# A change to a kernel

A Trainium2 kernel in raw Bass. Each change is traced through the code before it is run; then its result is given, and at the end why.

## The inputs

From the reference program:

~~~python
D_MODEL = 1024
BATCH = 1
SEQ = 256
DEPTH = 2
GRID_W = 64
CTX_LEN = 256
D_FF = ((8 * D_MODEL // 3 + 255) // 256) * 256
HALF_STEP = 0.5
N_MOD = 9
RMS_EPS = 1e-6
NEG_INF = -1e30
CONV_CH = D_MODEL // 4
CONV_K = 3
POOL_CH = D_MODEL // 4
POOL_WINDOWS = (2, 4, 8, 16)
POOL_GROUP = POOL_CH // 4
NA_HEAD_DIM = 64
NA_CH = D_MODEL // 2
NA_HEADS = NA_CH // NA_HEAD_DIM
NA_KH_MAX = 8
NA_KW = 16
NA_QC = 16
NA_KB = NA_QC + NA_KW - 1
D_MIX = CONV_CH + POOL_CH + NA_CH
OFF_B = CONV_CH
OFF_C = 2 * CONV_CH
OFF_P = 3 * CONV_CH
OFF_Q = 3 * CONV_CH + POOL_CH
OFF_K = OFF_Q + NA_CH
OFF_V = OFF_K + NA_CH
D_IN = OFF_V + NA_CH
HEAD_DIM = 64
SWA_Q_HEADS = 8
SWA_KV_HEADS = 2
SWA_WINDOW = 128
SB_HEADS = 8
SB_Q_BLOCK = 128
MOBA_HEADS = 8
MOBA_BLOCK = 256
MOBA_TOPK = 3
MOBA_Q_CHUNK = 16
BRANCH_WIDTH = 512
N_BRANCHES = 3
D_FF_2 = 2816
CONV_WIDTH = 3
ROPE_THETA = 10000.0
D_IN_2 = sum(IN_SIZES)
_drawn_inputs = setup_inputs
def setup_inputs(seed=0):
    out = dict(first_inputs(seed))
    for name, value in second_inputs(seed + 1).items():
        if name != "x":
            out[name + "_2"] = value
    return out
def setup_inputs(seed=0):
    import zlib
    import numpy as np
    out = dict(_drawn_inputs(seed))
    spreads = {}
    factors = {'b_mod': 2.696,
     'norm_g': 3.592,
     'rpb': 8.0,
     'norm_mix_2': 3.762,
     'sinks_2': 7.261,
     'norm_ffn_2': 2.798,
     'conv_b_2': 5.707,
     'norm_final_2': 2.822}
    for name, (base, spread) in spreads.items():
        noise = np.random.default_rng([zlib.crc32(name.encode()), seed]).standard_normal(out[name].shape)
        drawn = base * np.exp(spread * noise) if base else spread * noise
        out[name] = __import__('jax').numpy.asarray(drawn.astype(out[name].dtype))
    for name, factor in factors.items():
        out[name] = (out[name] * factor).astype(out[name].dtype)
    return out
~~~

## The kernel

This version passes the check below. Parts that the changes do not touch are left out, as marked.

~~~python
import concourse.bass as bass
from concourse import mybir
from contextlib import ExitStack
import numpy as np
F32 = mybir.dt.float32
F32R = mybir.dt.float32r
ALU = mybir.AluOpType
ACT = mybir.ActivationFunctionType
AX = mybir.AxisListType
P = 128
D = 1024
KD = D // P
S = 256
DEPTH = 2
DFF = 2816
FT = DFF // P
# ... lines 17 to 22 left out
N_QKV = 30
N_GATE = 24
# ... lines 25 to 38 left out
def constant_table():
    parts = {}
    row = np.arange(P)
    parts["ident"] = np.eye(P)
# ... lines 43 to 69 left out
    at, cols = 0, {}
    for name, a in parts.items():
        cols[name] = (at, at + a.shape[1])
        at += a.shape[1]
    return np.concatenate([a.astype(np.float32) for a in parts.values()], 1), cols
CONSTS, CONST_COLS = constant_table()
FIRST_COLS = CONST_COLS["ident"][1]
class Phase:
    def __init__(self, kind, n, k, width, source, start, **more):
        self.kind, self.n, self.k, self.width, self.source, self.start = kind, n, k, width, source, start
        self.more = more
        self.quads = more.get("quads") is not None
        self.lead = more.get("quads") or 0
        self.stride = 4
def build_program(nc, x, c, ctx, c_ctx, w_mod, b_mod, norm_g, ffn_w_in, ffn_w_out, w_in, conv_w, pool_w,
                  pool_scale, rpb, w_out, final_g, norm_mix_2, w_in_2, b_gate_2, sinks_2, w_branch_2,
                  w_out_2, norm_ffn_2, w_up_2, conv_w_2, conv_b_2, w_down_2, norm_final_2, consts, out):
    K = 1024
    base = 17 * K
    region = {}
    at = base
    for name, size in (("x", 16 * K), ("h", 32 * K), ("g", 40 * K), ("raw", 16 * K), ("hi", 16 * K), ("lo", 16 * K),
                       ("mod", 16 * K), ("bias", 12 * K), ("vt", 9 * K + 256), ("scr", 16 * K)):
        region[name] = at
        at += size
    top = [at]
# ... lines 96 to 101 left out
    X = fixed("X", [P, KD, 512], F32, region["x"])
# ... lines 103 to 106 left out
    U = fixed("U", [P, N_IN, 512], F32, region["g"])
# ... lines 108 to 114 left out
    bias_t = fixed("bias_t", [P, 8, 6, 64], F32, region["bias"])
# ... lines 116 to 119 left out
    piece_home = [region["g"] + 24 * K, region["g"] + 32 * K, region["vt"], region["mod"] + 8 * K, region["scr"], region["bias"]]
# ... lines 121 to 131 left out
    spread_copy = fixed("spread_copy", [P, S], F32, region["bias"] + 10 * K)
# ... lines 133 to 141 left out
    probs = fixed("probs", [P, 2, 2, 512], F32, region["scr"])
    probs_t = fixed("probs_t", [P, 2, 2, 512], F32, region["scr"] + 8 * K)
# ... lines 144 to 151 left out
    k_swap = fixed("k_swap", [P, S], F32, region["bias"] + 8 * K)
    rope_t = fixed("rope_t", [P, 2, S], F32, region["bias"] + 9 * K)
# ... lines 154 to 161 left out
    neg_max = small("neg_max", [P, 16])
# ... lines 163 to 206 left out
        a, b = CONST_COLS[name]
        return const[:, a:b]
    ident, rot, tri = table("ident"), table("rot"), table("tri")
    psum = nc.alloc_psum_tensor("psum", [P, 8, 512], F32)
    bank = [psum[:, b, :] for b in range(8)]
    STAT = bank[4]
# ... lines 213 to 218 stand in the diff
    s_ident = sem("s_ident")
    s_tables = sem("s_tables")
    s_rows_first = sem("s_rows_first")
    s_rows = sem("s_rows")
    s_rows_late = sem("s_rows_late")
    s_tok = [sem(f"s_tok{tb}") for tb in range(4)]
# ... lines 225 to 276 left out
    mix_pe = sem("mix_pe")
# ... lines 278 to 284 left out
    max_done = sem("max_done")
    sink_neg = sem("sink_neg")
    sink_ready = sem("sink_ready")
    exp_done = sem("exp_done")
# ... lines 289 to 291 left out
    pt_copy = sem("pt_copy")
    pv_done = sem("pv_done")
# ... lines 294 to 303 left out
    mix_pool = sem("mix_pool")
# ... lines 305 to 325 left out
    def gemm(kind, n, k, width, source, **more):
# ... lines 327 to 336 left out
        ph.two = width == S and (kind == "glu" or kind == "residual" and more.get("moving") == "g" and not more["stats"])
        ph.p0, ph.c0 = parts[0], copies[0]
# ... lines 339 to 342 left out
        before = [p for what, p in plan if what == "gemm"][-1:]
# ... lines 344 to 351 left out
        if plan and plan[-1][0] == "norm" and plan[-1][1].get("halves"):
            ph.more["halved"] = nm = plan[-1][1]
            nm["next"] = ph
        moving = more.get("moving", "h")
# ... lines 356 to 373 left out
    def norm(kind, **more):
# ... lines 375 to 377 left out
        halves = more.get("halves", False)
# ... lines 379 to 423 left out
    def ffn(width, w1, w2, seg, stats, conv_layer=None, quads_at={}, then_read={}):
        for third, tiles in enumerate(THIRDS):
            gemm("glu" if conv_layer is None else "conv_glu", 2 * tiles, KD, width,
                 pair_source(w1, third), pair=True, layer=conv_layer, third=third, quads=quads_at.get(("glu", third)))
            for read in then_read.get(third, ()):
                plan.append(("mod_read", read))
            gemm("residual", KD, tiles, width, plain_source(w2, 0, third * 8, tiles), seg=seg,
                 stats=stats and third == 2, moving="g", norm_next=n_norm[0], hidden_end=hidden[0],
                 quads=quads_at.get(("residual", third)))
# ... lines 433 to 479 left out
        ffn(S, w_up_2[layer], w_down_2[layer], None, True, conv_layer=layer)
# ... lines 481 to 483 left out
    counts = dict(job=0, masked=0, swa=0, inv=0, pv=0, out=0, vt=0, misc=0, sb=0, rope=0, bias=0)
    all_jobs = []
    def value_step(j, region):
        counts["pv"] += 1
        j["pv"], j["region"], j["out_free"] = counts["pv"], region, counts["out"]
# ... lines 489 to 491 left out
    def new_job(what, pair, qt, layer):
# ... lines 493 to 498 left out
        return dict(n=n, what=what, pair=pair, qt=qt, layer=layer, c0=4 * (n % 4), masked=counts["masked"],
                    swa=counts["swa"], inv=counts["inv"], first=False)
    def add_job(at, j, start, weights, turn, values):
        at(start, "scores", j)
        at(start + weights, "weights", j)
        at(start + turn, "turn", j)
        at(start + values, "values", j)
        if j["what"] != "near" or j["qt"] == 1:
            at(start + values, "out", j)
    IN_TICK = ("values", "sb_values", "weights", "turn", "scores", "sb_scores", "sb_log", "sb_remain", "out", "sb_out",
               "rope_add", "swap", "rope", "turn_v", "bias", "conv_in", "conv_out", "sigmoid", "unit")
    def ordered(ticks):
        return [item for tick in sorted(ticks) for item in sorted(ticks[tick], key=lambda item: IN_TICK.index(item[0]))]
    def block1_items(at_):
        two, layer = at_["streams"] == 2, at_["layer"]
        ticks = {}
        def at(tick, what, arg):
# ... lines 516 to 518 left out
        for q in range(at_["fill"].n):
            parts = at_["fill"].more["widths"][q] // S
            for part in range(parts):
                at(tick, "unit", (q, part, parts))
# ... lines 523 to 525 left out
        for j in range(6):
            at(j // 3, "bias", j)
        for j in range(4):
            at(3 + 2 * j, "turn_v", j)
        jobs = []
        for pair in range(4):
            if two:
                jobs.append(new_job("ctx", pair, 0, layer))
# ... lines 534 to 540 stand in the diff
        items = ordered(ticks)
        last_turn = max(i for i, item in enumerate(items) if item[0] == "turn")
        last_value = max(i for i, item in enumerate(items) if item[0] == "values")
        tail = items[last_turn + 1:last_value]
        steps = [("mix_step", k) for k in Y_ORDER]
        items = items[:last_turn] + [("conv_in", None), ("conv_out", None)] + steps[0:1] + [items[last_turn]] + steps[1:2] + \
            [("pooled", None)] + tail + items[last_value:] + steps[2:]
        at_["jobs"] = jobs
        return items
    def block2_items(at_):
        layer = at_["layer"]
        ticks = {}
        def at(tick, what, arg):
            ticks.setdefault(tick, []).append((what, arg))
        for q in range(at_["fill"].n):
            at(q, "unit", (q, 0, 1))
        for tick, tiles in ((0, (4,)), (1, (0, 1)), (2, (2, 3)), (17, (18, 19)), (20, (22, 23)), (24, (20, 21)), (26, (24, 25))):
            r = dict(tiles=tiles, r=counts["rope"])
            counts["rope"] += 1
            at(tick, "rope", r)
            at(tick + 1, "rope_add", r)
        at(1, "swap", None)
        for tick, j in ((4, 0), (12, 1), (14, 2), (25, 3), (28, 4)):
            at(tick, "turn_v", j)
        jobs = [new_job("swa", pair, 0, layer) for pair in range(4)]
        for m, j in enumerate(jobs):
            add_job(at, j, SWA_FIRST + 2 * m, 1, 3, 4)
        sb = []
        for pair in range(4):
# ... lines 570 to 572 left out
            at(12 + pair, "sb_scores", z)
            at(16 + pair // 2, "sb_log", z)
            at(19 + pair, "sb_remain", z)
            at(21 + pair, "sb_values", z)
            at(21 + pair, "sb_out", z)
        moba = [new_job("moba", pair, 0, layer) for pair in range(4)]
        for m, j in enumerate(moba):
            j["first"] = m == 0
            add_job(at, j, 25 + 4 * m, 2, 3, 4)
        for i, tick in enumerate((42, 44, 48)):
            at(tick, "sigmoid", i)
        at_["jobs"], at_["sb"] = jobs + moba, sb
# ... lines 585 to 587 left out
    for kind, ph in plan:
        if kind != "attend":
            continue
        ph["bias0"] = counts["bias"]
        if ph["block"] == 1:
            counts["bias"] += 6
# ... lines 594 to 598 left out
        ph["pv0"] = counts["pv"]
# ... lines 600 to 618 left out
            elif what == "rope":
                ph["misc_at"]["r", arg["r"]] = counts["misc"]
                for tile in arg["tiles"]:
                    ph["rope_at"][tile] = arg["r"] + 1
                counts["misc"] += 1
        assert done == sorted(done) and seen == sorted(seen)
# ... lines 625 to 630 stand in the diff
                z["log0"] = 3 * ph["sb"][0]["n"]
                z["turned"] = ph["jobs"][2 if z["first"] else 3]["n"] + 1
                z["free_z"] = ph["jobs"][3 if z["pair"] == 3 else 2]["pv"]
                z["free_scores"] = ph["jobs"][3]["n"] + 1
            ph["jobs"][4]["free_z"] = ph["sb"][3]["pv"]
        if ph["block"] == 1:
            ph["pair_out"] = {j["pair"]: j["out"] for j in ph["jobs"] if j["what"] == "near" and j["qt"] == 1}
            for j in ph["jobs"]:
                j["pair_scores"] = 1 + max(i["n"] for i in ph["jobs"] if i["pair"] == j["pair"])
# ... lines 640 to 694 left out
    def stat_width(nm):
        return 512 if nm["kind"] == "double" else nm.get("width", S)
    def moving_wait(ph, k):
        m = ph.more.get("moving", "h")
# ... lines 699 to 712 left out
    def at_least(eng, semaphore, value):
        if isinstance(value, int) and value <= 0:
            return
        eng.wait_ge(semaphore, value)
    def phase_steps(ph):
        return ph.n // ph.stride, ph.n % ph.stride
    def moving_of(ph):
        m = ph.more.get("moving", "h")
        if ph.kind in ("glu",) or (m == "h" and ph.more.get("dst") == "U"):
# ... lines 722 to 732 left out
    def _(sp):
# ... lines 734 to 737 left out
        def sp_tokens():
# ... lines 739 to 742 left out
            for j in range(START_QUADS):
                for p in (2 * j, 2 * j + 1):
                    at_least(sp, quad_pe, p - 5)
# ... lines 746 to 750 left out
        def load(ph, i, u):
# ... lines 752 to 754 left out
            kk, cc = weights.shape[1], weights.shape[2]
            at_least(sp, lo_done, t - 3)
            sp.dma_start(raw[:, slot, 0:kk * cc].rearrange("p (k c) -> p k c", c=cc), weights).then_inc(raw_in[slot], 16)
# ... lines 758 to 793 left out
    def _(act):
        def split_ahead(ph, u, i):
# ... lines 796 to 800 left out
            at_least(act, acc_done, t - 3)
            act.activation(w_hi[:, slot, :], raw[:, slot, :], ACT.Copy).then_inc(hi_done, 1)
# ... lines 803 to 809 left out
        def act_tokens():
            act.activation(warm[:, 0:1], eps[:, 0:1], ACT.Sqrt)
            for tb in range(4):
                act.wait_ge(s_tok[tb], 16)
                at_least(act, tok_sq, tb)
                act.activation(sq[:, :, :].rearrange("p a t -> p (a t)"), tokens_in[:, tb, :], ACT.Square,
                               accum_out=row_sum[:, tb:tb + 1]).then_inc(stat_done if tb == 3 else tok_sq, 1)
        def first_split(t):
# ... lines 818 to 820 left out
            at_least(act, slot_free, t - 3)
            act.activation(w_hi[:, t % SLOTS, :], raw[:, t % SLOTS, :], ACT.Copy).then_inc(hi_done, 1)
# ... lines 823 to 833 left out
        def square_half(nm, s, k):
# ... lines 835 to 840 left out
            act.activation(sq[:, k % 2, s * S:s * S + S], X[:, k, s * S:s * S + S], ACT.Square).then_inc(sq_done, 1)
# ... lines 842 to 845 left out
        def high_half(nm, s, k):
            seg = nm["seg"]
            act.wait_ge(n_mul, nm["a0"] + KD * s + k + 1)
            act.activation(H_hi[:, k, s * S:s * S + S], nm["tile"][:, k, :], ACT.Identity,
                           bias=modv[:, seg, 0, k, s:s + 1]).then_inc(h_hi_done, 1)
# ... lines 851 to 874 left out
        def act_gemm(ph):
            k = ph.kind
            squares = k == "residual" and ph.more["stats"]
            def square_after(f):
# ... lines 879 to 881 left out
                if "ends" in ph.more:
                    square(ph.more["norm_next"], f, src)
                    act.activation(T2[:, f, :], src, ACT.Copy, scale=vec("norm_final", f)).then_inc(final_gain, 1)
                    return
                square(ph.more["norm_next"], f, src, vec("final_g", f) if nm and nm["kind"] == "double" else None)
                if nm:
                    if nm["kind"] == "double":
                        act.wait_ge(gain_done, 1)
                    act.activation(XG_hi[:, f, :], src, ACT.Copy, scale=gain_of(nm, f)).then_inc(xg_hi, 1)
# ... lines 891 to 893 left out
            def step(i, first, last, n_units=ph.stride):
                for u in range(n_units):
# ... lines 896 to 905 left out
                    if k == "glu" and ph.two:
# ... lines 907 to 912 left out
                        if u < 2:
                            at_least(act, acc_free, step_end - ph.stride - 2 + 2 * u)
                        else:
                            at_least(act, g_lo_done, ph.g0 + 2 * i + u - 3)
                        act.activation(dst, bank[b][:, S:2 * S], ACT.Copy).then_inc(part_copied, 1)
                        for e in ((0, 1) if u == 3 else ()):
                            act.wait_ge(acc_free, step_end + 2 * e - 2)
                            act.activation(G_hi[:, 2 * i + e, 0:S], g32[:, e, 0:S], ACT.Copy).then_inc(g_hi_done, 1)
                    elif k == "glu":
                        step_end = ph.start + ph.stride * (i + 1)
                        if v < 2:
                            act.wait_ge(acc_done, t + 1)
                            at_least(act, acc_free, step_end - ph.stride - 2 + 2 * v)
                            act.activation(sil[:, v, 0:width], bank[b][:, 0:width], ACT.Silu).then_inc(silu_done, 1)
                        else:
                            act.wait_ge(acc_free, step_end + 2 * (v - 3))
                            act.activation(G_hi[:, 2 * i + v - 2, 0:width], g32[:, v - 2, 0:width],
                                           ACT.Copy).then_inc(g_hi_done, 1)
                    elif k == "conv_glu":
# ... lines 932 to 944 left out
                        if u < 2:
                            at_least(act, g_mul_done, g - GLU_TILES - 1)
                            dst = sil
                        else:
                            at_least(act, g_lo_done, g - 1)
                            dst = g32
                        act.activation(dst[:, u % 2, 0:S], bank[b][:, 0:S], ACT.Identity,
                                       scale=vec("conv_w_2", (layer * 3 + 2) * 2 * FT + f),
                                       bias=vec("conv_b_2", layer * 2 * FT + f)).then_inc(conv0_done, 1)
                    elif k == "branch" and i == 2 and u > 0:
                        merged_hi(u - 1)
            def merged_hi(u):
                act.wait_ge(merge_step, ph.merge0 + 4 + u + 1)
                for e in range(2):
                    ins = act.activation(H2_hi[:, 2 * u + e, :], merged[:, 2 * u + e, :], ACT.Copy)
# ... lines 960 to 977 left out
        def hidden_hi(ph, i, e):
            act.wait_ge(g_mul_done, ph.gm0 + 2 * i + e + 1)
            act.activation(G2_hi[:, 2 * i + e, :], g32[:, e, 0:S], ACT.Copy).then_inc(g_hi_done, 1)
# ... lines 981 to 983 left out
        def act_norm_stats(nm):
            r, width = nm["r"], nm.get("width", S)
            if nm.get("halves"):
                root_half(nm, 1)
                return
            if nm["kind"] == "first":
                act.wait_ge(tok_sq, 3)
                act.wait_ge(stat_done, 1)
                act.activation(rstd_tok[:, 0:4], row_sum[:, 0:4], ACT.Sqrt, scale=1.0 / D, bias=eps[:, 0:1]).then_inc(rms_done, 1)
# ... lines 993 to 998 left out
            ins = act.activation(rstd_tok[:, 0:width // P], stat_of(nm)[:, 0:width // P], ACT.Sqrt, scale=1.0 / D, bias=eps[:, 0:1])
            if nm["kind"] == "double":
                ins = act.activation(rstd_tok[:, 2:4], rstd_tok[:, 2:4], ACT.Sqrt, scale=1.0 / D, bias=eps2[:, 0:1])
            ins.then_inc(rms_done, 1)
        def act_norm(nm):
            r, width = nm["r"], nm.get("width", S)
            if nm["kind"] == "final":
                act.wait_ge(rstd_done, nm["root0"] + 1)
                for fh in range(2):
                    act.wait_ge(final_t, 2)
                    act.activation(tokens_out[:, 1, fh * 512:fh * 512 + 512], bank[6 + fh][:, :], ACT.Copy,
                                   scale=rstd_tok[:, 1:2]).then_inc(final_copy_act, 1)
                return
            if nm.get("halves"):
# ... lines 1013 to 1017 left out
            if nm["kind"] == "first":
                for k in range(KD):
# ... lines 1020 to 1022 left out
                    act.activation(H_hi[:, k, :], T1[:, k, :], ACT.Copy).then_inc(h_hi_done, 1)
# ... lines 1024 to 1026 left out
            elif nm["kind"] == "mod":
                seg = nm["seg"]
                for k in range(KD):
                    act.wait_ge(n_mul, nm["a0"] + k + 1)
                    act.activation(H_hi[:, k, 0:S], T1[:, k, 0:S], ACT.Identity, bias=modv[:, seg, 0, k, 0:1]) \
                       .then_inc(h_hi_done, 1)
            elif nm["kind"] in ("plain", "double"):
                for k in range(KD):
                    act.wait_ge(n_mul, nm["a0"] + k + 1)
                    act.activation(H2_hi[:, k, :], T2[:, k, :], ACT.Copy).then_inc(h_hi_done, 1)
                    if k == 2 and nm["next"].kind == "store":
                        split_ahead(nm["next"], 1, 0)
        def act_conv(mx):
            layer, w = mx["layer"], mx["streams"] * S
            act.wait_ge(mix_dve, mx["dve0"] + 1)
            for j in range(2):
                act.activation(U[:, 4 + j, 0:w], U[:, j, 0:w], ACT.Copy,
                               scale=vec("conv_w", (layer * 3 + 1) * 2 + j)).then_inc(mix_act, 1)
        def act_pooled(mx):
            layer = mx["layer"]
            for s in range(mx["streams"]):
                act.wait_ge(mix_pe, mx["pe0"] + 2 * s + 2)
                for j in range(2):
                    act.activation(U[:, 6 + j, s * S:s * S + S], bank[4 + s][:, j * S:j * S + S], ACT.Copy,
                                   scale=vec("pool_scale", layer * 2 + j)).then_inc(mix_act, 1)
        def act_unit(at_, q, part, parts, split=True):
# ... lines 1053 to 1055 left out
            if part == parts - 1:
# ... lines 1057 to 1062 left out
                if at_["block"] == 1:
                    act.activation(U[:, f, 0:width], src, ACT.Copy).then_inc(acc_free, 1)
                elif f < N_QKV:
                    act.activation(U2[:, f, :], src, ACT.Copy).then_inc(acc_free, 1)
                else:
                    act.activation(gates[:, f - N_QKV, :], src, ACT.Identity,
                                   bias=vec("b_gate", at_["layer"] * N_GATE + f - N_QKV)).then_inc(acc_free, 1)
        def act_scores(j):
            n, c0, what = j["n"], j["c0"], j["what"]
            act.wait_ge(max_done, n + 1)
            at_least(act, pt_done, n - 1)
            if j["first"]:
                act.wait_ge(pv_done, j["free_z"])
            if what == "near":
                cols = [(0, 512, 0)]
            elif what == "ctx":
                cols = [(0, S, 0), (S, 512, 1)]
            else:
                cols = [(0, P, 0), (P, 384, 1)]
# ... lines 1082 to 1088 stand in the diff
                ins = act.activation(sink_e[:, c0:c0 + 4], sink_e[:, c0:c0 + 4], ACT.Exp)
            ins.then_inc(exp_done, 1)
        def act_turn(j):
            n = j["n"]
# ... lines 1093 to 1099 stand in the diff
            act.activation(sb_e[j][:, :, :], sb_z[:, j, :, :], ACT.Abs).then_inc(sb_log, 1)
            act.wait_ge(sb_log, z["log0"] + 2 * j + 1)
            act.activation(sb_e[j][:, :, :], sb_e[j][:, :, :], ACT.Exp, scale=-1.0).then_inc(sb_log, 1)
        def act_sb_log(z):
            j = z["pair"]
            act.wait_ge(sb_log, z["log0"] + 8 + j)
            act.activation(sb_e[j][:, :, :], sb_e[j][:, :, :], ACT.Ln, bias=ones[:, 0:1]).then_inc(sb_log, 1)
        def act_sb_remain(z):
            z_ = sb_z[:, z["pair"], :, :]
            act.wait_ge(sb_diff, z["n"] + 1)
            act.activation(z_, z_, ACT.Exp).then_inc(sb_weight, 1)
# ... lines 1111 to 1114 left out
        def act_attend(at_):
            split, turned = set(), set()
            for what, arg in at_["items"]:
                if what == "unit":
                    act_unit(at_, *arg, split=arg[0] not in split)
                elif what == "scores":
# ... lines 1121 to 1124 left out
                    if arg["what"] == "swa" and arg["pair"] > 0:
                        last = at_["jobs"][arg["pair"] - 1]
# ... lines 1127 to 1156 left out
    def _(dve):
# ... lines 1158 to 1169 left out
        def dve_tokens():
            for q in range(8):
                tb, h = q // 2, q % 2
                dve.wait_ge(init_t, q + 2)
                dve.tensor_copy(X[:, 4 * h:4 * h + 4, tb * P:tb * P + P], bank[q % 4].rearrange("p (f t) -> p f t", t=P)) \
# ... lines 1175 to 1183 left out
        def piece_rows(p):
            a = p % 2
            dve.wait_ge(quad_pe, p + 1)
            at_least(dve, quad_turned, p - 1)
            dve.tensor_copy(mod_rows[:, 2 * P * a:2 * P * a + 2 * P], bank[5 + a][:, 0:2 * P]).then_inc(quad_rows, 1)
        def piece_sums(p):
# ... lines 1190 to 1192 left out
            dve.tensor_reduce(modv[:, 0, 1 - a, 2 * j:2 * j + 2, :], src, AX.X, ALU.add).then_inc(quad_summed, 1)
        def quad_products(q, u):
            n = 16 * (q - START_QUADS)
            for k in (2 * u, 2 * u + 1):
                if k % 4 == 0:
                    dve.wait_ge(quad_in[k // 4], 16 * (q - START_QUADS + 1))
                if k == 0:
                    at_least(dve, quad_folded, 3 * (q - START_QUADS) - 2)
# ... lines 1201 to 1209 left out
        def quad_reduce(q):
            n = q - START_QUADS
            dve.wait_ge(quad_step, 16 * n + 16)
            dve.tensor_reduce(quad_cols[:, 0, :], quad_acc[:, :, :].rearrange("p s (b c) -> p (s b) c", c=32), AX.X, ALU.add,
# ... lines 1214 to 1252 left out
        def first_norm(nm):
            def spread_pair(j):
                for k in (2 * j, 2 * j + 1):
                    dve.tensor_tensor(T1[:, k, :], X[:, k, :], STAT[:, :], ALU.mult).then_inc(n_mul, 1)
# ... lines 1257 to 1386 left out
        def dve_gemm(ph):
# ... lines 1388 to 1397 left out
            def step(i, first, last, n_units=ph.stride):
# ... lines 1399 to 1401 left out
                for u in range(n_units):
# ... lines 1403 to 1414 left out
                    if k == "glu" and ph.two:
                        dst = (sil if v < 2 else g32)[:, v % 2, 0:S]
                        dve.wait_ge(part_copied, ph.c0 + 4 * i + v + 1)
# ... lines 1418 to 1450 left out
                    elif k == "residual":
# ... lines 1452 to 1456 left out
                        elif ph.two:
                            dve.scalar_tensor_tensor(X[:, f, 0:S], bank[b][:, S:2 * S], modv[:, ph.more["seg"], 2, f, 0:1],
                                                     X[:, f, 0:S], ALU.mult, ALU.add).then_inc(parts_added, 1)
# ... lines 1460 to 1462 left out
                        else:
                            for s in range(width // S):
                                cols = slice(s * S, s * S + S)
                                ins = dve.scalar_tensor_tensor(X[:, f, cols], bank[b][:, cols],
                                                               modv[:, ph.more["seg"], 2, f, s:s + 1], X[:, f, cols],
# ... lines 1468 to 1471 left out
                    elif k == "store" and first and ph.more.get("scale_first"):
# ... lines 1473 to 1512 left out
        def dve_norm_stats(nm):
            r, width = nm["r"], stat_width(nm)
            if nm.get("halves"):
# ... lines 1516 to 1530 left out
            for tb in range(width // P):
                ins = dve.tensor_scalar(rstd_diag[:, tb, :], ident, rstd_tok[:, tb:tb + 1], None, ALU.mult)
            ins.then_inc(diag_done, 1)
        def dve_norm(nm):
            width, kind = nm.get("width", S), nm["kind"]
            if nm.get("halves"):
# ... lines 1537 to 1557 left out
            if kind == "mod":
                dve.wait_ge(mod_ready, 2 * nm["seg"] + 1)
                seg = nm["seg"]
                for k in range(KD + 2):
                    if k < KD:
                        dve.scalar_tensor_tensor(T1[:, k, 0:S], X[:, k, 0:S], modv[:, seg, 1, k, 0:1], STAT[:, 0:S],
# ... lines 1564 to 1568 left out
            else:
                dve.tensor_copy(spread_copy[:, :], spread_of(nm)).then_inc(rs_copied, 1)
                for k in range(KD):
# ... lines 1572 to 1579 left out
                    src = X[:, k, 0:S] if kind == "double" else X2[:, k, :]
                    dve.scalar_tensor_tensor(T2[:, k, :], src, gain_of(nm, k), spread_of(nm), ALU.mult, ALU.mult).then_inc(n_mul, 1)
        def dve_renorm():
            for k in range(KD):
                dve.scalar_tensor_tensor(X2[:, k, :], X[:, k, 0:S], vec("final_g", k), STAT[:, 0:S],
# ... lines 1585 to 1629 left out
        def dve_rope(at_, r):
# ... lines 1631 to 1633 left out
            at_least(dve, rope_dve, r["r"])
# ... lines 1635 to 1647 left out
                dve.tensor_scalar(sink[:, :], sink[:, :], -1.0, None, ALU.mult).then_inc(sink_neg, 1)
                dve.wait_ge(sink_neg, 1)
        def dve_scores(at_, j):
            n, c0, what, pair = j["n"], j["c0"], j["what"], j["pair"]
            dve.wait_ge(sc_done, n + 1)
            if what == "near":
# ... lines 1654 to 1667 stand in the diff
                dve.scalar_tensor_tensor(score2[:, :, 0:384], score2[:, :, 0:384], SCALE, mask, ALU.mult, ALU.add) \
                   .then_inc(mask_done, 1)
                dve.wait_ge(mask_done, j["masked"])
                dve.tensor_reduce(neg_max[:, c0:c0 + 2], score2[:, :, 0:P], AX.X, ALU.max, negate=True)
                ins = dve.tensor_reduce(neg_max[:, c0 + 2:c0 + 4], score2[:, :, P:384], AX.X, ALU.max, negate=True)
                if what == "swa":
# ... lines 1674 to 1676 left out
                    m = neg_max[:, c0:c0 + 4].rearrange("p (s e) -> p s e", e=2)
                    sunk = sink[:, h:h + 2].unsqueeze(1).to_broadcast([P, 2, 2])
                    dve.tensor_tensor(m, m, sunk, ALU.min).then_inc(max_done, 1)
                    dve.wait_ge(max_done, n + 1)
                    dve.tensor_tensor(sink_e[:, c0:c0 + 4].rearrange("p (s e) -> p s e", e=2), m, sunk, ALU.subtract) \
                       .then_inc(sink_ready, 1)
                else:
                    ins.then_inc(max_done, 1)
        def dve_weights(j):
            n, c0, what = j["n"], j["c0"], j["what"]
            ns = 2 if what == "near" else 4
            dve.wait_ge(exp_done, n + 1)
            if what == "swa":
                dve.tensor_tensor(row_sum[:, c0:c0 + 4], row_sum[:, c0:c0 + 4], sink_e[:, c0:c0 + 4], ALU.add) \
                   .then_inc(inv_step, 1)
                dve.wait_ge(inv_step, j["inv"] - 1)
            dve.reciprocal(row_inv[:, c0:c0 + ns], row_sum[:, c0:c0 + ns]).then_inc(inv_step, 1)
# ... lines 1694 to 1700 left out
            for a, b, si in cols:
                for e in range(2):
                    c = c0 + (2 * e + si if what == "ctx" else 2 * si + e)
                    ins = dve.tensor_scalar(probs[:, n % 2, e, a:b], probs[:, n % 2, e, a:b], row_inv[:, c:c + 1], None, ALU.mult)
            ins.then_inc(p_ready, 1)
        def dve_split_out(j, hi, lo):
            src = out_cols(j)
            dve.wait_ge(pv_done, j["pv"])
# ... lines 1709 to 1715 left out
        def dve_sb_scores(z):
# ... lines 1717 to 1721 left out
            dve.scalar_tensor_tensor(sb_z[:, z["pair"], :, :], score2[:, :, 0:384], SCALE, mask, ALU.mult, ALU.add) \
# ... lines 1723 to 1728 left out
        def dve_sb_remain(z):
            z_ = sb_z[:, z["pair"], :, :]
            dve.wait_ge(sb_remain, z["n"] + 1)
            dve.tensor_tensor(z_, z_, turn2[:, :, 0:384], ALU.subtract).then_inc(sb_diff, 1)
        def dve_sb_out(z):
            dve_split_out(z, O_hi[:, 4 + z["pair"], :], O_lo[:, 4 + z["pair"], :])
        def dve_attend(at_):
            for what, arg in at_["items"]:
# ... lines 1737 to 1748 left out
                elif what == "bias":
# ... lines 1750 to 1789 left out
    def _(pool):
# ... lines 1791 to 1810 left out
        def square_sum(r, width):
            nm = norms[r]
            at_least(pool, stat_done, nm["set0"])
# ... lines 1814 to 1819 left out
        def square_sum_halves(nm):
            at_least(pool, stat_done, nm["set0"])
# ... lines 1822 to 1833 left out
        def pool_gemm(ph):
# ... lines 1835 to 1844 left out
            elif k == "residual" and ph.more["stats"]:
                nm = ph.more.get("raw_split")
# ... lines 1847 to 1897 left out
        for kind, ph in plan:
# ... lines 1899 to 1904 left out
            elif kind == "attend":
                if ph["block"] == 1:
                    if ph["layer"] + 1 < DEPTH:
                        pool.wait_ge(max_done, ph["jobs"][-1]["n"] + 1)
# ... lines 1909 to 1916 left out
    def _(pe):
        def pe_vectors(tile):
            pe.transpose(bank[6 + tile][:, 0:P], rows_in[:, tile, :], ident).then_inc(init_t, 1)
# ... lines 1920 to 2017 left out
        def residual_halves(ph):
            nm, kk = ph.more["halves"], ph.k
# ... lines 2020 to 2102 left out
        def raw_units(ph, n, nm):
            kk = ph.k
# ... lines 2105 to 2117 left out
            for k in range(kk - 2, kk):
                pe.wait_ge(xg_lo, nm["x0"] + k + 1)
                for v in range(n):
                    ins = raw_product(v, k)
                    if k == kk - 1:
                        ins.then_inc(acc_done, 1)
        def pe_gemm(ph):
            width, kk = ph.width, ph.k
            m = ph.more.get("moving", "h")
            if ph.kind == "branch":
                pe.wait_ge(o_done, ph.more["outs"])
            def step(i, first, last, n_units=ph.stride):
                raw = ph.more.get("raw_first") if first or ph.kind == "store" else None
# ... lines 2131 to 2136 left out
                for u in range(n_units):
# ... lines 2138 to 2142 left out
                    if "ends" in ph.more:
                        for f in FINAL_TURNS.get(4 * i + u, ()):
# ... lines 2145 to 2148 left out
                    if joint and u == 0:
                        if m == "g":
# ... lines 2151 to 2153 left out
                            order = [(v, k) for v in range(joint) for k in range(kk - 2)] + \
                                    [(v, k) for k in range(kk - 2, kk) for v in range(joint)]
                        else:
                            at_least(pe, acc_free, ph.start - (1 if m == "merged" else 0))
                            order = [(v, k) for k in range(kk) for v in range(joint)]
                        for v, k in order:
# ... lines 2160 to 2169 left out
                            else:
                                pe.matmul(o, wh, xh[:, k, 0:width], start=k == 0, stop=False)
                                pe.matmul(o, wl, xh[:, k, 0:width], start=False, stop=False)
                                ins = pe.matmul(o, wh, xl[:, k, 0:width], start=False, stop=k == kk - 1)
                            if k == kk - 1:
# ... lines 2175 to 2189 left out
                    at_least(pe, acc_free, value)
                    if ph.kind == "branch":
                        for half in range(2):
                            for k in range(kk):
# ... lines 2194 to 2198 left out
                                ins = pe.matmul(o, wh, xl[:, 4 * i + k, :], start=False, stop=k == kk - 1)
                    elif m == "y":
                        for k in range(kk):
                            ins = y_product(ph, bank[b], b_w, k, k == 0, k == kk - 1)
                    else:
                        for k in range(kk):
# ... lines 2205 to 2213 left out
                            ins = pe.matmul(o, wh, xl[:, k, 0:width], start=False, stop=k == kk - 1)
# ... lines 2215 to 2262 left out
        def final_turn(f):
# ... lines 2264 to 2266 left out
            for tb in range(2):
                ins = pe.transpose(bank[4 + 2 * tb + f // 4][:, f % 4 * P:f % 4 * P + P], T2[:, f, tb * P:tb * P + P], ident)
            if f >= KD - 2:
                ins.then_inc(final_t, 1)
        def spare(n):
            for _ in range(n):
                pe.matmul(bank[7][:, 0:S], ident, const[:, 0:S], start=True, stop=True)
# ... lines 2274 to 2286 left out
        def pe_norm_stats(nm):
            if "next" not in nm:
# ... lines 2289 to 2294 left out
                if nm["kind"] == "first":
                    pe.wait_ge(c_ready, 1)
                    piece_products(0)
                    pe.matmul(bank[4][:, 0:S], ident, const[:, 0:FIRST_COLS].unsqueeze(1).to_broadcast([P, 2, P]), start=True, stop=True)
                    piece_products(1)
                else:
                    pe_stats(nm)
                pe_spread(nm)
        def pe_pooled(at_):
# ... lines 2304 to 2309 stand in the diff
                    pe.matmul(bank[4 + s][:, j * S:j * S + S], pool_bd[:, j, :], pool_c[:, s, j, :], start=True, stop=True) \
                      .then_inc(mix_pe, 1)
        def pe_mix_step(at_, k):
            ph, mx = at_["after"], at_["mixed"]
            if k >= 4:
                pe.wait_ge(o_done, at_["pair_out"][k - 4])
# ... lines 2316 to 2347 left out
        def pe_turn_v(at_, j):
# ... lines 2349 to 2351 left out
            at_least(pe, misc_read, at_["misc_at"]["v", j])
            col = 0
            for tile in tiles:
                for tb in range(4 if at_["block"] == 1 else 2):
                    ins = pe.transpose(MISC[:, col:col + P], src[:, tile, tb * P:tb * P + P], ident)
                    col += P
            ins.then_inc(vt_t, 1)
        def pe_rope(at_, r):
            w, t0 = len(r["tiles"]), r["tiles"][0]
            pe.wait_ge(acc_free, max(stored(at_, r["tiles"][-1]), at_["fill"].start))
            at_least(pe, misc_read, at_["misc_at"]["r", r["r"]])
# ... lines 2363 to 2369 stand in the diff
                pe.wait_ge(rope_dve, max(at_["rope_at"][pair], at_["rope_at"][4]))
                pe.wait_ge(k_swap_done, j["layer"] + 1)
            else:
                pe.wait_ge(rope_dve, max(at_["rope_at"][18 + pair], at_["rope_at"][22 + pair]))
            if what == "near":
                segs = [(j["qt"] * P, 0, 512, 0)]
# ... lines 2376 to 2379 left out
            for q0, a, b, k0 in segs:
                for e in range(2):
                    rows_ = slice(HD * e, HD * e + HD)
                    if at_["block"] == 1:
                        q, kk = U[rows_, 8 + pair, q0:q0 + P], U[rows_, 12 + pair, k0:k0 + b - a]
                    elif what == "swa":
                        q = U2[rows_, pair, q0:q0 + P]
# ... lines 2387 to 2398 stand in the diff
                cols = [0, S, P, S + P]
            else:
# ... lines 2401 to 2407 stand in the diff
            pe.wait_ge(pt_copy, n + 1)
            at_least(pe, o_done, j["out_free"])
            o = out_cols(j)
            if what == "near":
                q = j["qt"] * P
                steps = [(pair * 512 + kb * P, kb * P, kb * P + P, q, q + P) for kb in range(4)]
# ... lines 2414 to 2423 left out
            for i, (v0, a, b, q0, q1) in enumerate(steps):
                for e in range(2):
                    v = v0 + HD * (pair // 2 if what == "swa" else e)
                    ins = pe.matmul(o[HD * e:HD * e + HD, q0:q1], vt[:, v:v + HD], probs_t[:, n % 2, e, a:b],
                                    start=i == 0, stop=i == len(steps) - 1)
            ins.then_inc(pv_done, 1)
        def pe_sb_scores(at_, z):
            j = z["pair"]
            pe.wait_ge(acc_free, max(stored(at_, 6 + j), stored(at_, 10 + j)))
            if z["first"]:
                pe.wait_ge(exp_done, z["free_scores"])
            else:
                pe.wait_ge(sb_scaled, z["n"])
            for a, b, k0, q0 in ((0, S, 0, 0), (S, 384, P, P)):
                for e in range(2):
                    rows_ = slice(HD * e, HD * e + HD)
                    ins = pe.matmul(score2[:, e, a:b], U2[rows_, 10 + j, k0:k0 + P], U2[rows_, 6 + j, q0:q0 + b - a],
                                    start=True, stop=True)
            ins.then_inc(sb_scores, 1)
        def pe_sb_remain(at_, z):
            pe.wait_ge(sb_soft, z["n"] + 1)
            if z["first"]:
                pe.wait_ge(pt_copy, z["free_scores"])
            else:
                pe.wait_ge(sb_diff, z["n"])
            for e in range(2):
                x_ = sb_e[z["pair"]][:, e, :]
                pe.matmul(turn2[:, e, 0:S], tri, x_[:, 0:S], start=True, stop=False)
                pe.matmul(turn2[:, e, P:S], ones[:, :], x_[:, S:384], start=False, stop=True)
                ins = pe.matmul(turn2[:, e, S:384], tri, x_[:, S:384], start=True, stop=True)
            ins.then_inc(sb_remain, 1)
        def pe_sb_values(at_, z):
            j = z["pair"]
            pe.wait_ge(sb_weight, z["n"] + 1)
            at_least(pe, o_done, z["out_free"])
# ... lines 2459 to 2520 left out
~~~

## The check

Each version is built for the chip and then run in the instruction-level simulator with its race detector on. The run must end, and the outputs must be finite and agree with the reference within bounds. A version can fail by a data race, a semaphore race, a deadlock, NaN or inf, wrong values, a read of memory that it has not written, or a refusal by the build. The simulator fills memory that was never written with NaN and refuses most reads of bytes that still belong to an earlier tile.

## Change 1, to the kernel above

~~~diff
--- before.py
+++ after.py
@@ -213,6 +213,10 @@
     STATS = [bank[4], bank[6]]
     MISC, OUT = bank[2], bank[3]
     score2, turn2 = psum[:, 4:6, :], psum[:, 6:8, :]
+    def score_of(j):
+        return psum[:, 4 + 2 * (j["n"] % 2):6 + 2 * (j["n"] % 2), :] if j.get("paired") else score2
+    def turn_of(j):
+        return psum[:, 4 + 2 * (j["n"] % 2):6 + 2 * (j["n"] % 2), :] if j.get("paired") else turn2
     def sem(name):
         return nc.alloc_semaphore(name)
     raw_in = [sem(f"raw_in{slot}") for slot in range(SLOTS)]
@@ -534,7 +538,8 @@
             jobs += [new_job("near", pair, qt, layer) for qt in range(2)]
         for m, j in enumerate(jobs):
             if two:
-                add_job(at, j, 2 * m, 1, 3, 4)
+                j["paired"] = True
+                add_job(at, j, 2 + 4 * (m // 2), 1 + m % 2, 3, 4)
             else:
                 late = m < 7
                 add_job(at, j, 2 + 12 * m // 7, 1, 2 + late, 3 + late)
@@ -625,6 +630,8 @@
         ph["outs"] = counts["out"]
         for j in ph["jobs"]:
             all_jobs.append(j)
+            if j.get("paired") and j["n"] % 2 == 0:
+                j["pv"] += 1
             j["free_t"] = all_jobs[j["n"] - 2]["pv"] if j["n"] > 1 else 0
         if ph["block"] == 2:
             for z in ph["sb"]:
@@ -1082,7 +1089,7 @@
             for a, b, si in cols:
                 for e in range(2):
                     c = c0 + (2 * e + si if what == "ctx" else 2 * si + e)
-                    ins = act.activation(probs[:, n % 2, e, a:b], score2[:, e, a:b], ACT.Exp, bias=neg_max[:, c:c + 1],
+                    ins = act.activation(probs[:, n % 2, e, a:b], score_of(j)[:, e, a:b], ACT.Exp, bias=neg_max[:, c:c + 1],
                                          accum_out=row_sum[:, c:c + 1])
             if what == "swa":
                 act.wait_ge(sink_ready, j["swa"])
@@ -1093,7 +1100,7 @@
             w = 512 if j["what"] in ("near", "ctx") else 384
             act.wait_ge(pt_done, n + 1)
             at_least(act, pv_done, j["free_t"])
-            act.activation(probs_t[:, n % 2, :, 0:w], turn2[:, :, 0:w], ACT.Copy).then_inc(pt_copy, 1)
+            act.activation(probs_t[:, n % 2, :, 0:w], turn_of(j)[:, :, 0:w], ACT.Copy).then_inc(pt_copy, 1)
         def act_sb_scores(z):
             j, n = z["pair"], z["n"]
             act.wait_ge(sb_scaled, n + 1)
@@ -1654,14 +1661,14 @@
                 rr = 2 - 2 * j["qt"]
                 if pair == 0:
                     dve.wait_ge(bias_done, at_["bias0"] + 6)
-                dve.tensor_tensor(score2[:, :, 0:S].rearrange("p e (r k) -> p e r k", k=64),
-                                  score2[:, :, 0:S].rearrange("p e (r k) -> p e r k", k=64),
+                dve.tensor_tensor(score_of(j)[:, :, 0:S].rearrange("p e (r k) -> p e r k", k=64),
+                                  score_of(j)[:, :, 0:S].rearrange("p e (r k) -> p e r k", k=64),
                                   mirrored(bias_t[:, 2 * pair:2 * pair + 2, rr:rr + 4, :]),
                                   ALU.add).then_inc(mask_done, 1)
                 dve.wait_ge(mask_done, j["masked"])
-                dve.tensor_reduce(neg_max[:, c0:c0 + 2], score2, AX.X, ALU.max, negate=True).then_inc(max_done, 1)
+                dve.tensor_reduce(neg_max[:, c0:c0 + 2], score_of(j), AX.X, ALU.max, negate=True).then_inc(max_done, 1)
             elif what == "ctx":
-                dve.tensor_reduce(neg_max[:, c0:c0 + 4], psum[:, 4:6, :].rearrange("p e (s t) -> p (e s) t", t=S), AX.X, ALU.max,
+                dve.tensor_reduce(neg_max[:, c0:c0 + 4], score_of(j).rearrange("p e (s t) -> p (e s) t", t=S), AX.X, ALU.max,
                                   negate=True).then_inc(max_done, 1)
             else:
                 mask = table("m_band" if what == "swa" else "m_causal").unsqueeze(1).to_broadcast([P, 2, 384])
@@ -2304,6 +2311,8 @@
             mx = at_["mixed"]
             pe.wait_ge(s_small, 16 + 64 * (mx["layer"] + 1))
             pe.wait_ge(exp_done, at_["jobs"][-1]["n"] + 1)
+            if at_["jobs"][-1].get("paired"):
+                pe.wait_ge(pt_copy, at_["jobs"][-2]["n"] + 1)
             for s in range(mx["streams"]):
                 pe.wait_ge(mix_pool, mx["q_pool"][s])
                 for j in range(2):
@@ -2363,7 +2372,12 @@
             pe.matmul(MISC[:, 0:w * S], rot, U2[:, t0:t0 + w, :], start=True, stop=True).then_inc(rope_pe, 1)
         def pe_scores(at_, j):
             n, pair, what = j["n"], j["pair"], j["what"]
-            at_least(pe, exp_done, n)
+            if j.get("paired"):
+                at_least(pe, pt_copy, n - 1)
+            else:
+                at_least(pe, exp_done, n)
+                if all_jobs[n - 1].get("paired"):
+                    pe.wait_ge(pt_copy, n)
             if at_["block"] == 1:
                 pe.wait_ge(acc_free, stored(at_, 8 + pair))
             elif what == "swa":
@@ -2387,12 +2401,13 @@
                         kk = (U2[rows_, 4, 0:b - a] if pair // 2 == e else k_swap[rows_, 0:b - a])
                     else:
                         q, kk = U2[rows_, 18 + pair, q0:q0 + P], U2[rows_, 22 + pair, 0:b - a]
-                    ins = pe.matmul(score2[:, e, a:b], q, kk, start=True, stop=True)
+                    ins = pe.matmul(score_of(j)[:, e, a:b], q, kk, start=True, stop=True)
             ins.then_inc(sc_done, 1)
         def pe_turn(at_, j):
             n, what = j["n"], j["what"]
             pe.wait_ge(p_ready, n + 1)
-            at_least(pe, pt_copy, n)
+            if not j.get("paired"):
+                at_least(pe, pt_copy, n)
             if what == "near":
                 cols = [0, P, 2 * P, 3 * P]
             elif what == "ctx":
@@ -2401,7 +2416,7 @@
                 cols = [0, P, 2 * P]
             for e in range(2):
                 for i, c in enumerate(cols):
-                    ins = pe.transpose(turn2[:, e, i * P:i * P + P], probs[:, n % 2, e, c:c + P], ident)
+                    ins = pe.transpose(turn_of(j)[:, e, i * P:i * P + P], probs[:, n % 2, e, c:c + P], ident)
             ins.then_inc(pt_done, 1)
         def pe_values(at_, j):
             n, pair, what = j["n"], j["pair"], j["what"]
~~~

### Trace

1. The diff in order, without judgement.
 - `score_of`/`turn_of`: for a paired job, PSUM banks 4,5 (even `n`) or 6,7 (odd `n`), both for scores and for the transposed weights.
 - `block1_items`: with two streams, start `2 + 4 * (m // 2)`, weights at `1 + m % 2`, turn at 3, values at 4.
 - Plan loop: even paired jobs get `j["pv"] += 1`, which also feeds `free_t`.
 - `act_scores`, `act_turn`, `dve_scores`: operands go through the helpers.
 - `pe_pooled`: an extra wait on `pt_copy`.
 - `pe_scores`: paired waits `pt_copy >= n-1`; unpaired after paired adds `pt_copy >= n`.
 - `pe_turn`: the `pt_copy >= n` wait is dropped for paired jobs; its output moves.

2. Schedule. Twelve jobs: ctx0, near00, near01, ctx1, near10, near11, ctx2, near20, near21, ctx3, near30, near31, with n = 0..11 in the first such phase. Jobs 0,1: scores at tick 2, weights at 3 and 4, turns at 5, values at 6. Jobs 2,3: scores at 6. Jobs 10,11: scores at 22, weights at 23 and 24, turns at 25, values at 26. In the old schedule job m started at 2m. Odd m still start at 2m and even m start two ticks later. Can a job run before its Q, K, V units or `turn_v`? No start moved earlier, and `turn_v` at 3, 5, 7, 9 precedes its users as before.

3. Banks, first pair. Job 0 scores go to 4,5 and job 1 scores to 6,7. Job 1 may now write 6,7 while DVE still reads bank 6 as `STATS[1]`. `pe_scores` has `pe.wait_ge(acc_free, stored(at_, 8 + pair))`. Likely closed, though `stored` is on left-out lines. Transposes and spare products there are PE writes, on the same in-order queue.

4. Reuse inside one job. `pe_turn` of job 0 overwrites banks 4,5, which held its scores. It waits `p_ready >= 1`; `dve_weights` reaches that after `exp_done >= 1`; `act_scores` followed `max_done >= 1`. Every read of the scores is finished. The dropped `pt_copy` wait protected a shared turn2, and job 1 now turns in 6,7, so it needs only its own chain.

5. Reuse between jobs. Job 2 scores into 4,5, with `pt_copy >= 1`: the copy of job 0 has finished reading. Job 3 waits for 2, covering job 1. Job 11 waits for 10, covering job 9. ACT issues the turns in order, so the counts name the right jobs. For n = 0 and 1 the bounds are -1 and 0, and `at_least` skips them.

6. Do the engines cross-wait for ever? PE: scores 0, scores 1, turn 0, turn 1, values 0, values 1, scores 2, scores 3. ACT: exp 0, exp 1, copy 0, copy 1, exp 2. DVE: max 0, max 1, weights 0, weights 1, max 2, max 3, outs. Scores 2 needs copy 0, which needs turn 0 and old values only. Max 2 needs scores 2, which does not wait for any out. Exp 2 needs max 2 and `pt_done >= 1`. No cycle appears.

7. Slots in SBUF. `probs[n % 2]`: exp 2 waits `pt_done >= 1`, so turn 0 has read it. `neg_max`, `row_sum` and `row_inv` use `c0 = 4 * (n % 4)`, four slots with only two jobs live. `probs_t[n % 2]`: copy 2 waits `free_t` = `pv` of job 0, now one higher (values 1 also done). Values 1 was issued at tick 6 and copy 2 is at tick 9, so the stronger wait can be met.

8. OUT is bank 3. Values 0 and values 1 now run back to back, then out 0. Would DVE read bank 3 while PE writes it for near00? `dve_split_out` has `dve.wait_ge(pv_done, j["pv"])`, and the even job's value is 2, so both products are finished. Values 1 waits `out_free`, the count before out 0, so this is no cycle. Job 2 (near01) is even and its out waits for ctx1 too. Values of the next pair are planned after both outs, so `out_free` includes them. The Trainium skill's PSUM rule against two engines in one bank and quadrant is respected.

9. Contents of OUT. If ctx0 and near00 took the same columns, values 1 would destroy ctx0. The region choice (around lines 600 to 618) and `out_cols` are left out. A region derived from the out count would collide here, as out 0 now follows values 1; a region fixed by kind would not. Nothing printed shows a collision. `start=True` for near00 clears flags, not the finished ctx data, by the PSUM page.

10. Does the ctx output overwrite Q columns still needed? `pair_scores` exists as a bound over a whole pair. For pair 0 it is 3; out ctx0 is at tick 6, where scores of near01 come earlier in `IN_TICK`. Pair 1: ctx1 out at 10, job 5 scores at 10. Pair 2: 18 and 18. Pair 3: 22 and 22. PE can issue each score without the out, so a wait there can be met.

11. Tail. `last_turn` is turn 11; turn 10 stays before `conv_in`. Then a mix step, turn 11, a mix step, `pooled`, values 10, values 11. `pooled` writes banks 4,5, which held turn 10. The added `pt_copy >= jobs[-2] + 1`, i.e. 11, covers that read; turn 11 is in 6,7. Copy 10 needs values 9 at most, issued at tick 22. The banks of the mix steps are on left-out lines, but `pooled` and the last turn already excluded 4 to 7 there.

12. Leaving the paired phase. An unpaired job 12 waits `exp_done >= 12` and `pt_copy >= 12`, so bank 4,5 turns are read; its turn waits `pt_copy >= 12` for 6,7. `all_jobs[n - 1]` at n = 0 would index the last entry, but job 0 of a two-stream phase takes the paired branch.

13. Legality: each view keeps shape [P, 2, 512]; each matmul output stays in one bank, and DVE instructions keep a single PSUM tensor input.

14. Forecast: each new bank reuse has its wait. The riskiest new access is out 0 reading bank 3 beside values 1, closed by `j["pv"] += 1`. What remains open is the unprinted region choice of OUT. A pass is the likelier result.

Verdict before the run: it passes the check (chance of passing: 77 in 100).

### Result

The version passed the check.

## Why change 1 passed

A near version failed with a data race:

~~~text
PsumBankConflict: PSUM bank conflict (core 0): PE WRITE(psum) and the earlier Activation READ(psum) both use PSUM bank 4, partitions 0-31, and nothing orders them: the earlier instruction is Activation instruction #245 and engine PE is only synchronized with Activation instructions through #244.
Prior Instruction I-2642 : ACT Activation wait:S[pv_done]>=10 out=[dt.float32@probs_t_93_set:[[2048, 128], [1, 1024]]] in=[dt.float32@psum_set+2048:[[4096, 128], [1, 1024]], 0, 1, 0] func=ActivationFunctionType.Copy  update:S[pt_copy]++1
[cut]
~~~

From that version to this one:

~~~diff
--- before.py
+++ after.py
@@ -2312,4 +2312,6 @@
             pe.wait_ge(s_small, 16 + 64 * (mx["layer"] + 1))
             pe.wait_ge(exp_done, at_["jobs"][-1]["n"] + 1)
+            if at_["jobs"][-1].get("paired"):
+                pe.wait_ge(pt_copy, at_["jobs"][-2]["n"] + 1)
             for s in range(mx["streams"]):
                 pe.wait_ge(mix_pool, mx["q_pool"][s])
~~~

The easiest place to break is the end of the paired phase. `turn_of(j)` moves the transposed weights of an even job from `turn2` (banks 6, 7) into banks 4, 5. `pe_pooled` writes `bank[4 + s]`, and its old guard, `exp_done` of the last job, covers ACT's reads only up to that job's Exp, which ACT runs (tick 22) before the copy of job 10 (tick 25). That sufficed in the passing kernel, where every turn sat in banks 6 and 7.

In a phase numbered n = 0 to 11, job 10 turns in banks 4, 5 and `act_turn` copies them out. `pe.wait_ge(pt_copy, at_["jobs"][-2]["n"] + 1)`, here 11, orders the pooled product after that copy.

The near version lacks exactly this wait. Its message names a PE write and an ACT Copy at `psum_set+2048`; with 512 fp32 per bank this is bank 4. The copy waits `pv_done>=10`: job 8 has `pv` 9, raised to 10 by `j["pv"] += 1`, and job 10 takes it as `free_t`. So it is likely job 10's copy against the pooled matmul; the PE instruction itself is not printed.

The deciding rule comes from the message and the PSUM page: two engines in one bank and quadrant must be ordered. Job 11's turn is in banks 6, 7 and needs no such wait here.

The trace in hindsight. The forecast was right. Step 11 decided it: turn 10 in banks 4, 5, `pooled` writing them, and the wait for 11.

Step 8 is false in "Values of the next pair are planned after both outs". In this phase `add_job` gives an out only to ctx and to near with `qt == 1`, so jobs 0 and 1 have one out between them, job 0's.

Steps 9 and 10 rested on left-out region and output lines, and step 11's words on the mix steps' banks were a guess. The simulator pass settles these doubts for this version's check: no collision in OUT, no overwritten Q columns and no mix-step bank conflict was reported. It settles nothing about the chip.

To carry over. When a change moves a buffer into PSUM banks that a later stage also writes, list every reader now in those banks at the hand-over and check that the later stage waits for each, since its old wait covered only the former readers.
